# A change to a kernel

A Trainium2 kernel in Tile. Each change is traced through the code before it is run; then its result is given, and at the end why.

## The inputs

From the reference program:

~~~python
D_MODEL = 2048
BATCH = 1
SEQ = 256
DEPTH = 2
CHUNK = 64
N_LEFT_CHUNKS = 8
BAND = (N_LEFT_CHUNKS + 1) * CHUNK
HEAD_DIM = 64
N_HEADS = D_MODEL // HEAD_DIM
D_FF = 4 * D_MODEL
N_A_LAYERS = DEPTH // 2
N_B_LAYERS = DEPTH - N_A_LAYERS
DECAY_LORA = 96
ICLR_LORA = 96
GATE_LORA = 256
REL_CLIP = 256
RMS_EPS = 1e-6
GN_EPS = 64e-5
kernel_name = "rwkv7_yoco_chunk_band_attn_adaln"
_drawn_inputs = setup_inputs
def setup_inputs(seed: int = 0) -> dict:
    key = jax.random.key(seed)
    ks = iter(jax.random.split(key, 64))
    D = D_MODEL
    nrm = lambda shape, s: jax.random.normal(next(ks), shape, jnp.float32) * s
    nA, nB, L = N_A_LAYERS, N_B_LAYERS, DEPTH
    return {
        "x": nrm((BATCH, SEQ, D), 1.0),
        "c": nrm((BATCH, D), 1.0),
        "w_ada": nrm((L, D, 6 * D), 0.5 * D ** -0.5),
        "b_ada": nrm((L, 6 * D), 0.01),
        "g_mix": 1.0 + nrm((L, D), 0.02),
        "g_mlp": 1.0 + nrm((L, D), 0.02),
        "w_up": nrm((L, D, D_FF), D ** -0.5),
        "w_down": nrm((L, D_FF, D), D_FF ** -0.5),
        "rwkv_mu": jax.random.uniform(next(ks), (nA, 6, D), jnp.float32),
        "rwkv_w_r": nrm((nA, D, D), D ** -0.5),
        "rwkv_w_k": nrm((nA, D, D), D ** -0.5),
        "rwkv_w_v": nrm((nA, D, D), D ** -0.5),
        "rwkv_w_o": nrm((nA, D, D), D ** -0.5),
        "rwkv_w0": -1.0 + nrm((nA, D), 0.5),
        "rwkv_w1": nrm((nA, D, DECAY_LORA), D ** -0.5),
        "rwkv_w2": nrm((nA, DECAY_LORA, D), 0.5 * DECAY_LORA ** -0.5),
        "rwkv_a0": nrm((nA, D), 0.5),
        "rwkv_a1": nrm((nA, D, ICLR_LORA), D ** -0.5),
        "rwkv_a2": nrm((nA, ICLR_LORA, D), 0.5 * ICLR_LORA ** -0.5),
        "rwkv_g1": nrm((nA, D, GATE_LORA), D ** -0.5),
        "rwkv_g2": nrm((nA, GATE_LORA, D), GATE_LORA ** -0.5),
        "rwkv_k_k": 0.85 + nrm((nA, D), 0.05),
        "rwkv_k_a": 1.0 + nrm((nA, D), 0.05),
        "rwkv_r_k": nrm((nA, N_HEADS, HEAD_DIM), 0.1),
        "rwkv_ln_w": 1.0 + nrm((nA, D), 0.02),
        "rwkv_ln_b": nrm((nA, D), 0.01),
        "attn_w_q": nrm((nB, D, D), D ** -0.5),
        "attn_w_o": nrm((nB, D, D), D ** -0.5),
        "attn_rel_bias": nrm((nB, N_HEADS, 2 * REL_CLIP + 1), 0.5),
        "w_ada_kv": nrm((D, 2 * D), 0.5 * D ** -0.5),
        "b_ada_kv": nrm((2 * D,), 0.01),
        "g_kv": 1.0 + nrm((D,), 0.02),
        "w_k_shared": nrm((D, D), D ** -0.5),
        "w_v_shared": nrm((D, D), D ** -0.5),
        "g_final": 1.0 + nrm((D,), 0.02),
    }
def setup_inputs(seed=0):
    import zlib
    import numpy as np
    out = dict(_drawn_inputs(seed))
    spreads = {}
    factors = {'g_mix': 5.607,
     'g_mlp': 8.757,
     'rwkv_k_k': 152.824,
     'rwkv_ln_w': 180.298,
     'rwkv_ln_b': 200.0,
     'b_ada_kv': 8.0,
     'g_kv': 53.864,
     'g_final': 24.487,
     'attn_rel_bias': 17.066}
    for name, (base, spread) in spreads.items():
        noise = np.random.default_rng([zlib.crc32(name.encode()), seed]).standard_normal(out[name].shape)
        drawn = base * np.exp(spread * noise) if base else spread * noise
        out[name] = __import__('jax').numpy.asarray(drawn.astype(out[name].dtype))
    for name, factor in factors.items():
        out[name] = (out[name] * factor).astype(out[name].dtype)
    return out
~~~

## The kernel

This version passes the check below. Parts that the changes do not touch are left out, as marked.

~~~python
import math
from contextlib import ExitStack, nullcontext
import numpy as np
import concourse.bacc as _bacc
import concourse.bass as bass
import concourse.tile as tile
from concourse import mybir
from concourse.bass_utils import run_bass_kernel_spmd
F32 = mybir.dt.float32
F32R = mybir.dt.float32r
AF = mybir.ActivationFunctionType
ALU = mybir.AluOpType
AX = mybir.AxisListType
P = 128
D = 2048
T = 256
KT = D // P
DFF = 8192
NQ = 2
FT = DFF // NQ // P
NPAIR = D // P
C = 64
H = C // 2
RMS_EPS = 1e-6
GN_EPS = 64e-5
SCALED = 12
TE = T + 2
HK = 8
VECS = ["g_mix0", "g_mix1", "g_mlp0", "g_mlp1", "g_kv", "g_final",
        "mu0", "mu1", "mu2", "mu3", "mu4", "mu5",
        "w0", "a0", "k_k", "k_a", "r_k", "ln_w", "ln_b"]
VI = {n: i for i, n in enumerate(VECS)}
def _constants():
    i = np.arange(C)
    parts, at = [], {}
    def put(name, a):
        a = np.asarray(a, np.float32)
        if a.shape[0] == C:
            a = np.concatenate([a, a], 0)
        at[name] = (sum(p.shape[1] for p in parts), a.shape[1])
        parts.append(a)
    put("cols", np.tile(np.array([RMS_EPS, GN_EPS, -0.5, 1.0, 1 / 32], np.float32), (P, 1)))
    put("ones", np.ones((P, P)))
    put("ident", np.eye(P))
    strict = (i[:, None] < i[None, :])
    incl = (i[:, None] <= i[None, :])
    put("ui", np.concatenate([strict, incl], 1))
    for l in range(5):
        b = 1 << l
        m = ((i[:, None] // (2 * b) == i[None, :] // (2 * b))
             & (i[:, None] % (2 * b) >= b) & (i[None, :] % (2 * b) < b))
        put(f"lev{l}", np.tile(-m.T[:H, :H].astype(np.float32), (2, 1)))
    put("eye", np.eye(C))
    put("eye_h", np.tile(np.eye(H), (2, 1)))
    p = np.arange(P)
    bones = (p[:, None] // C == p[None, :] // C).astype(np.float32)
    put("bones", bones)
    put("cen", np.eye(C) - 1 / C)
    put("reset", np.tile((np.arange(T) % C != 0).astype(np.float32), (P, 1)))
    return np.concatenate(parts, 1), at
CST, CST_AT = _constants()
QS = [slice(H * i, H * i + H) for i in range(4)]
C_RMS, C_GN, C_MHALF, C_ONE, C_32ND = range(5)
class Pair:
    EARLY = 8
    def __init__(self, body, j, v, tw, ta, tg, e01):
        self.b, self.j, self.v, self.tw, self.ta, self.tg, self.e01 = body, j, v, tw, ta, tg, e01
        self.heads = (slice(0, C), slice(C, P))
    def s(self, name="s", bufs=10):
        return self.b.pw.tile([P, T], F32, tag=name, bufs=bufs, name=name)
    def big(self, name, bufs):
        return self.b.pw.tile([P, 4, P], F32, tag=name, bufs=bufs, name=name)
    @staticmethod
    def ch(t):
        return t.rearrange("p (c t) -> p c t", t=C)
    def each(self, o, lhsT, rhs):
        for c in range(4):
            for K in self.heads:
                self.b.nc.tensor.matmul(o(c)[K], lhsT(c)[K], rhs(c)[K], start=True, stop=True)
    def tiles(self, o, lhsT, rhs, pairs):
        for c in range(4):
            for R, K in pairs:
                self.b.nc.tensor.matmul(o[QS[K], c, :], lhsT[QS[R], c, :], rhs[QS[R], c, :], start=True, stop=True,
                                        tile_position=(H * R, H * K))
    def parts(self, func, src, scale=1.0, eng=None):
        nc, pw = self.b.nc, self.b.pw
        H, L = (pw.tile([P, T], F32R, tag=n, bufs=2, name=n) for n in ("sH", "sL"))
        nc.scalar.activation(H, src, func, scale=scale)
        if func != AF.Copy:
            t = self.s("pt", 2)
            nc.scalar.activation(t, src, func, scale=scale)
            src = t
        (eng or nc.gpsimd).tensor_tensor(out=L, in0=src, in1=H, op=ALU.subtract)
        return H, L
    def head_sums(self, ps, parts):
        for i, t in enumerate(parts):
            self.b.nc.tensor.matmul(ps, self.b.bones, t, start=(i == 0), stop=(i == 1))
    def early(self):
        b, nc, j, k, r, v, s, ch = self.b, self.b.nc, self.j, self.k, self.r, self.v, self.s, self.ch
        pw, vec, cst, e01 = b.pw, b.vec, b.cst, self.e01
        lw = pw.tile([96, 2, P], F32, tag="lw", bufs=2, name="lw")
        nc.sync.dma_start(out=lw, in_=b.d["lora2"][j, :96, 0:2])
        self.lg = pw.tile([P, 2, P], F32, tag="lg", bufs=2, name="lg")
        nc.sync.dma_start(out=self.lg, in_=b.d["lora2"][j, :, 2:4])
        z = b.psm()
        nc.tensor.matmul(z[:, 0:T], lw[:, 0, :], self.tw, start=True, stop=True)
        nc.tensor.matmul(z[:, T:2 * T], lw[:, 1, :], self.ta, start=True, stop=True)
        sw, a = s(), s()
        for o, at, b0 in ((sw, 0, "w0"), (a, T, "a0")):
# ... lines 110 to 118 left out
        yield
        pss = b.psm()[:, :T]
        self.head_sums(pss, sq)
        cum = s()
        nc.vector.tensor_tensor_scan(out=cum, data0=cst("reset"), data1=sw, initial=0.0, op0=ALU.mult, op1=ALU.add)
        e0, e1 = e01[:, :, 0:C], e01[:, :, 1:C + 1]
        nc.scalar.activation(e1, ch(cum), AF.Exp, scale=-1.0)
        e2 = s()
        nc.scalar.activation(e2, cum, AF.Exp)
        self.pc = pw.tile([P, 4, 1], F32, tag="pc", bufs=3, name="pc")
        nc.gpsimd.tensor_copy(self.pc, e01[:, :, C:C + 1])
        yield
        rs, ss, rr = s(), s(), s()
# ... lines 132 to 134 left out
        nc.scalar.activation(rr, rs, AF.Square)
        km = s()
        nc.gpsimd.tensor_scalar(out=km, in0=a, scalar1=-1.0, scalar2=vec("k_a", j), op0=ALU.add, op1=ALU.mult)
        self.bh, self.kh = s("bh", 2), s("kh", 2)
        nc.gpsimd.tensor_tensor(out=self.bh, in0=a, in1=e2, op=ALU.mult)
        yield
        nc.vector.scalar_tensor_tensor(out=rr, in0=rr, scalar=-0.5, in1=ss, op0=ALU.mult, op1=ALU.mult)
        nc.vector.scalar_tensor_tensor(out=rs, in0=rr, scalar=1.5, in1=rs, op0=ALU.add, op1=ALU.mult)
        kk = s()
        nc.vector.scalar_tensor_tensor(out=kk, in0=k, scalar=vec("k_k", j), in1=rs, op0=ALU.mult, op1=ALU.mult)
        nc.vector.scalar_tensor_tensor(out=km, in0=km, scalar=1.0, in1=k, op0=ALU.add, op1=ALU.mult)
        yield
        kr = self.kr = self.big("kr", 3)
        nc.vector.tensor_tensor(out=kr[:, :, 0:C], in0=ch(kk), in1=e0, op=ALU.mult)
        nc.vector.tensor_tensor(out=self.bh, in0=self.bh, in1=kk, op=ALU.mult)
        nc.vector.tensor_tensor(out=kr[:, :, C:P], in0=ch(r), in1=e1, op=ALU.mult)
        rkp = s()
        nc.vector.scalar_tensor_tensor(out=rkp, in0=r, scalar=vec("r_k", j), in1=km, op0=ALU.mult, op1=ALU.mult)
        nc.vector.tensor_tensor(out=self.kh, in0=km, in1=e2, op=ALU.mult)
        rkp = self.parts(AF.Copy, rkp)
        yield
        bk = self.bk = pw.tile([P, 2, 4, C], F32, tag="bk", bufs=3, name="bk")
        pt = b.psm().rearrange("p (a c k) -> p a c k", a=2, c=4)
        self.each(lambda c: pt[:, 0, c, :], lambda c: ch(v)[:, c, :], lambda c: cst("cen"))
        nc.scalar.copy(bk[:, 1], pt[:, 0])
        yield
        pbn = b.psm()[:, :T]
        self.head_sums(pbn, rkp)
        nc.vector.tensor_tensor(out=v, in0=pbn, in1=v, op=ALU.mult)
        yield
    def invert(self):
        b, nc, s, ch, kr, bk, bh, kh = self.b, self.b.nc, self.s, self.ch, self.kr, self.bk, self.bh, self.kh
        cst, pp = b.cst, b.pp
        def every(name):
            return cst(name).unsqueeze(1).to_broadcast([P, 4, H])
        def half(name, bufs):
            return b.pw.tile([P, 4, H], F32, tag=name, bufs=bufs, name=name)
        ui = cst("ui").unsqueeze(1).to_broadcast([P, 4, P])
        pg = pp.tile([P, 4, P], F32, tag="gr", bufs=1, name="gr")
        self.each(lambda c: pg[:, c, :], lambda c: ch(bh)[:, c, :], lambda c: kr[:, c, :])
        da, co, u = half("da", 2), half("co", 2), half("u", 2)
        for i, K in enumerate(QS):
            n = H * (i % 2)
            nc.scalar.copy(da[K], pg[K, :, n:n + H])
        nc.gpsimd.tensor_tensor(out=u, in0=da, in1=every("lev0"), op=ALU.mult)
        for K in QS[::2]:
            nc.scalar.mul(co[K], pg[K, :, H:C], -1.0)
        ba = self.ba = self.big("ba", 2)
        nc.vector.tensor_tensor(out=u, in0=u, in1=every("eye_h"), op=ALU.add)
        nc.vector.tensor_tensor(out=ba[:, :, C:P], in0=pg[:, :, C:P], in1=ui[:, :, C:P], op=ALU.mult)
        ts = []
        for src in (bh, kh):
            t = s()
            nc.gpsimd.tensor_tensor(out=ch(t), in0=ch(src), in1=self.pc.to_broadcast([P, 4, C]), op=ALU.mult)
            ts.append(t)
        yield
        uf = self.u = b.uf[self.j % 2]
        down, up = ((0, 1), (2, 3)), ((1, 1), (3, 3))
        for l in range(1, 6):
            tt_, xs = half("tt", 1), half("xs", 1)
            nc.vector.transpose(out=tt_.rearrange("p c t -> p (c t)"), in_=u.rearrange("p c t -> p (c t)"))
            pi = pp.tile([P, 16, H], F32, tag="iv", bufs=1, name="iv")[:, 0:4, :]
            if l < 5:
                al = half("al", 2)
                nc.gpsimd.tensor_tensor(out=al, in0=da, in1=every(f"lev{l}"), op=ALU.mult)
                self.tiles(pi, al, tt_, [(i, i) for i in range(4)])
                nc.scalar.copy(xs, pi)
            else:
                self.tiles(pi, co, tt_, down)
                for i, K in enumerate(QS):
                    if i % 2:
                        nc.scalar.copy(xs[K], pi[K])
                    nc.gpsimd.tensor_copy(uf[K, :, H * (i % 2):H * (i % 2) + H], tt_[K])
            yield
            pi = pp.tile([P, 16, H], F32, tag="iv", bufs=1, name="iv")[:, 0:4, :]
            if l < 5:
                self.tiles(pi, xs, u, [(i, i) for i in range(4)])
                nc.vector.tensor_tensor(out=u, in0=u, in1=pi, op=ALU.add)
            else:
                self.tiles(pi, u, xs, up)
                for K in QS[1::2]:
                    nc.vector.tensor_copy(uf[K, :, 0:H], pi[K])
            if l == 1:
                pt = b.psm().rearrange("p (a c k) -> p a c k", a=2, c=4)
                for i, t in enumerate(ts):
                    self.each(lambda c: pt[:, i, c, :], lambda c: ch(t)[:, c, :], lambda c: cst("eye"))
                nc.scalar.copy(ba[:, :, 0:C], pt[:, 0])
                nc.scalar.copy(bk[:, 0], pt[:, 1])
            if l == 2:
                pg = pp.tile([P, 4, P], F32, tag="gr", bufs=1, name="gr")
                self.each(lambda c: pg[:, c, :], lambda c: ch(kh)[:, c, :], lambda c: kr[:, c, :])
                mk = self.mk = self.big("mk", 2)
                nc.vector.tensor_tensor(out=mk, in0=pg, in1=ui, op=ALU.mult)
            yield
    def late(self):
        b, nc, j, s, ch, v = self.b, self.b.nc, self.j, self.s, self.ch, self.v
        kr, ba, mk, bk, u, pc, heads = self.kr, self.ba, self.mk, self.bk, self.u, self.pc, self.heads
        pw, pp = b.pw, b.pp
        pyt = pp.tile([P, 2, T], F32, tag="py", bufs=1, name="py")
        py = pyt[:, 0, :]
        ra = self.big("ra", 1)
        zs = None
        for c in range(4):
            pch = pp.tile([P, 2, C], F32, tag="chn", bufs=1, name="chn")
            g = pw.tile([P, C], F32, tag="g", bufs=2, name="g")
            for K in heads:
                nc.tensor.matmul(pch[K, 0, :], mk[K, c, 0:C], bk[K, 1, c, :], start=True, stop=(c == 0))
            if c:
                for K in heads:
                    nc.tensor.matmul(pch[K, 0, :], kr[K, c, 0:C], zs[K, :], start=False, stop=True)
            nc.scalar.copy(g, pch[:, 0, :])
            if c == 0:
                pr = b.psm().rearrange("p (c k) -> p c k", c=4)
                self.each(lambda c: pr[:, c, :], lambda c: u[:, c, :], lambda c: ba[:, c, :])
                nc.scalar.mul(ra, pr, -1.0)
            yield
            if c < 3:
                for K in heads:
                    nc.tensor.matmul(pch[K, 1, :], bk[K, 0, c, :], bk[K, 1, c, :], start=True, stop=False)
                for K in heads:
                    nc.tensor.matmul(pch[K, 1, :], ra[K, c, 0:C], g[K, :], start=False, stop=True)
                zn = pw.tile([P, C], F32, tag="zs", bufs=2, name="zs")
                if c == 0:
                    nc.vector.tensor_copy(zn, pch[:, 1, :])
                else:
                    nc.vector.scalar_tensor_tensor(out=zn, in0=zs, scalar=pc[:, c, :], in1=pch[:, 1, :],
                                                   op0=ALU.mult, op1=ALU.add)
            for K in heads:
                nc.tensor.matmul(ch(py)[K, c, :], bk[K, 1, c, :], mk[K, c, C:P], start=True, stop=False)
            if c:
                for K in heads:
                    nc.tensor.matmul(ch(py)[K, c, :], zs[K, :], kr[K, c, C:P], start=False, stop=False)
            for K in heads:
                nc.tensor.matmul(ch(py)[K, c, :], g[K, :], ra[K, c, C:P], start=False, stop=True)
            if c < 3:
                zs = zn
            else:
                sq = self.parts(AF.Square, py, eng=nc.vector)
            yield
        var, pg = pyt[:, 1, :], pyt[:, 1, :]
        self.head_sums(var, sq)
        rg = s("sl", 3)
        nc.scalar.activation(rg, var, AF.Ln, scale=1.0 / C, bias=b.col(C_GN))
        nc.scalar.activation(rg, rg, AF.Exp, scale=-0.5)
        nc.vector.scalar_tensor_tensor(out=rg, in0=py, scalar=b.vec("ln_w", j), in1=rg, op0=ALU.mult, op1=ALU.mult)
        yield
        for i in range(2):
            nc.tensor.matmul(pg, self.lg[:, i, :], self.tg[:, i, :], start=(i == 0), stop=(i == 1))
        nc.vector.scalar_tensor_tensor(out=rg, in0=v, scalar=b.vec("ln_b", j), in1=rg, op0=ALU.add, op1=ALU.add)
        nc.vector.tensor_tensor(out=v, in0=pg, in1=rg, op=ALU.mult)
        yield
class Body:
    RAW_BUFS = 6
    MLP_RING = 6
    ATT_RING = 2
    W_BUFS = 3
    SLOTS = 11
    DRAIN_STEPS = (14, 14, 16)
    ADA_SLOTS = (1, 2, 4, 6, 8, 9)
    def __init__(self, ctx, tc, d):
        self.tc, self.nc, self.d, self.ctx = tc, tc.nc, d, ctx
    def cst(self, name, rows=slice(None)):
        o, n = CST_AT[name]
        return self.csts[rows, o:o + n]
    def col(self, i, rows=slice(None)):
        o, _ = CST_AT["cols"]
        return self.csts[rows, o + i:o + i + 1]
    def vec(self, name, kt=None):
        i = VI[name]
        return self.vecs[:, i, :] if kt is None else self.vecs[:, i, kt:kt + 1]
    def raw(self, src, shape=None, ring=None):
        pool, tag, bufs = ring or (self.wp, "raw", self.RAW_BUFS)
        t = pool.tile([P, HK * P], F32, tag=tag, bufs=bufs, name=tag)
        if shape is not None:
            t = t.rearrange("p (a b) -> p a b", a=shape)
        self.nc.sync.dma_start(out=t, in_=src)
        return t
    def halves(self, raw, lo=0):
        nc = self.nc
        H = self.wp.tile([P, HK, P], F32R, tag="wH", bufs=self.W_BUFS, name="wH")
        L = self.wp.tile([P, HK, P], F32R, tag="wL", bufs=self.W_BUFS, name="wL")
        Hf, Lf = (t.rearrange("p a b -> p (a b)")[:, lo:] for t in (H, L))
        raw = raw[:, lo:]
        nc.scalar.copy(Hf, raw)
        self.nhalf += 1
        eng = nc.gpsimd if self.pool_every and self.nhalf % self.pool_every == 0 else nc.vector
        eng.tensor_tensor(out=Lf, in0=raw, in1=Hf, op=ALU.subtract)
        return H, L
    def weight_part(self, src, lo, hi):
        half, at = lo // HK * HK * P, lo % HK * P
        t = self.wp.tile([P, HK * P], F32, tag="raw", bufs=self.RAW_BUFS, name="raw")
        n = at if hi == KT else 0
        self.nc.sync.dma_start(out=t[:, n:], in_=src[:, half + n:half + HK * P])
        return [self.halves(t, n)] * (KT // HK)
    def weight(self, src):
        return [self.halves(self.raw(src[:, i * HK * P:(i + 1) * HK * P])) for i in range(KT // HK)]
    def proj(self, ps, w, a, kts=(0, KT), first=True, last=True):
        nc = self.nc
        for kt in range(*kts):
            H, L = w[kt // HK]
            i = kt % HK
            nc.tensor.matmul(ps, H[:, i, :], a(kt)[:, 0, :], start=(first and kt == 0), stop=False)
            nc.tensor.matmul(ps, H[:, i, :], a(kt)[:, 1, :], start=False, stop=False)
            ins = nc.tensor.matmul(ps, L[:, i, :], a(kt)[:, 0, :], start=False, stop=(last and kt == KT - 1))
        return ins.ins
    def proj2(self, ps, w, a, kts=(0, KT), first=True, last=True):
        nc = self.nc
        for kt in range(*kts):
            H, L = w[kt // HK]
            i = kt % HK
            nc.tensor.matmul(ps, H[:, i, :], a(kt), start=(first and kt == 0), stop=False)
            ins = nc.tensor.matmul(ps[:, 0, :], L[:, i, :], a(kt)[:, 0, :], start=False,
                                   stop=(last and kt == KT - 1))
        return ins.ins
    def new_hl(self):
        return self.hp.tile([P, KT, 2, TE], F32R, tag="aHL", bufs=2, name="aHL")
    def ada_src(self, layer, part):
        if layer == "kv":
            at, w = 2 * 96 + 16 * part, self.d["w_ada_kv"]
        else:
            at, w = 96 * layer + 16 * part, self.d["w_ada"][layer]
        return w[:, part * D:(part + 1) * D], self.bada[:, at:at + KT]
    def ada_work(self, layer, part):
# ... lines 358 to 361 left out
        for half in range(KT // HK):
            self.fin(HK)
            acc = self.wp.tile([P, n_], F32, tag="acc", bufs=1, name="acc")
# ... lines 365 to 376 left out
    def ada_sum(self, acc, dst, half, bias):
        nc = self.nc
        ps = self.psm()[:, :HK]
        for n in range(HK):
            for g in range(0, P, 32):
                nc.tensor.matmul(ps[g:g + 32, n:n + 1], acc[:, n * P + g:n * P + g + 32], self.col(C_ONE),
                                 start=True, stop=True, tile_position=(0, g))
            if n == HK - 1:
                o = slice(half * HK, (half + 1) * HK)
                nc.vector.tensor_tensor(out=dst[:, o], in0=ps, in1=bias[:, o], op=ALU.add)
            yield
    def fin(self, n):
        for _ in range(n):
            next(self.fins, None)
    def ada_all(self):
        for layer, part in [(0, 2), (0, 4), (0, 3), (0, 5), ("kv", 1), ("kv", 0),
                            (1, 1), (1, 0), (1, 2), (1, 4), (1, 3), (1, 5)]:
            yield from self.ada_work(layer, part)
            self.ada_done.add((layer, part))
    def mark(self):
        dve = self.nc.vector.engine
        self.after = next(i for i in reversed(self.nc.cur_bb.bb.instructions) if i.engine == dve)
    def ada(self, n=1):
        with self.tc.issue_after(self.after) if self.after is not None else nullcontext():
            for _ in range(n):
                next(self.adas, None)
    def last_pe(self):
        pe = self.nc.tensor.engine
        return next(i for i in reversed(self.nc.cur_bb.bb.instructions) if i.engine == pe)
    def ada_need(self, *keys):
        while not all(k in self.ada_done for k in keys):
            next(self.adas, None)
        self.fin(HK)
    def gain(self, g, key):
        t = self.gains[g] = self.gp.tile([P, KT], F32, name=f"gain_{g}")
        self.nc.vector.scalar_tensor_tensor(out=t, in0=self.mods[key], scalar=1.0, in1=self.vec(g),
                                            op0=ALU.add, op1=ALU.mult)
        return t
    def ss_reset(self):
        self.ss = self.np.tile([P, T], F32, tag="ss", bufs=1, name="ss")
    def ss_add(self, x, n, eng=None):
        nc = self.nc
        if n == 0:
            nc.scalar.activation(self.ss, x, AF.Square)
        else:
            sq = self.scr[:, n % 2, :]
            nc.scalar.activation(sq, x, AF.Square)
            (eng or nc.gpsimd).tensor_tensor(out=self.ss, in0=self.ss, in1=sq, op=ALU.add)
    def rstd(self, ps=None):
        nc = self.nc
        if ps is None:
            ps = self.psm()[:, :T]
            nc.tensor.matmul(ps, self.cst("ones"), self.ss, start=True, stop=True)
        v, u = (self.scr[:, i, :] for i in (2, 3))
        nc.vector.tensor_scalar(out=v, in0=ps, scalar1=1.0 / D, scalar2=RMS_EPS, op0=ALU.mult, op1=ALU.add)
        y = self.np.tile([P, T], F32, tag="rstd", bufs=1, name="rstd")
# ... lines 433 to 438 left out
    def scaled(self, hl, n, x, gain):
        nc = self.nc
        H, L = hl[:, n, 0, 0:T], hl[:, n, 1, 0:T]
        g = gain[:, n:n + 1]
        nc.scalar.activation(H, x, AF.Copy, scale=g)
        nc.vector.scalar_tensor_tensor(out=L, in0=x, scalar=g, in1=H, op0=ALU.mult, op1=ALU.subtract)
    def normed(self, hl, g, rstd, gain, sh):
        nc = self.nc
        ns = range(4 * g, 4 * g + 4)
        t = self.scr
        nc.vector.tensor_tensor(out=t, in0=self.x[:, 4 * g:4 * g + 4, :],
                                in1=rstd.unsqueeze(1).to_broadcast([P, 4, T]), op=ALU.mult)
        for i, n in enumerate(ns):
            for o in (hl[:, n, 0, 0:T], t[:, i, :]):
                nc.scalar.activation(o, t[:, i, :], AF.Identity, scale=gain[:, n:n + 1], bias=sh[:, n:n + 1])
        nc.vector.tensor_tensor(out=hl[:, 4 * g:4 * g + 4, 1, 0:T], in0=t, in1=hl[:, 4 * g:4 * g + 4, 0, 0:T],
                                op=ALU.subtract)
    def shift_col(self, hl, sh):
        nc = self.nc
        H, L = hl[:, :, 0, :], hl[:, :, 1, :]
        s = sh.unsqueeze(2).to_broadcast([P, KT, TE - T])
        nc.scalar.copy(H[:, :, T:TE], s)
        nc.vector.tensor_tensor(out=L[:, :, T:TE], in0=s, in1=H[:, :, T:TE], op=ALU.subtract)
    def split(self, hl, n, src, eng=None):
        nc = self.nc
        H, L = hl[:, n, 0, 0:T], hl[:, n, 1, 0:T]
        nc.scalar.copy(H, src)
        (eng or nc.vector).tensor_tensor(out=L, in0=src, in1=H, op=ALU.subtract)
    def run(self):
        nc, tc, d = self.nc, self.tc, self.d
        ctx = self.ctx
        gp = self.gp = ctx.enter_context(tc.tile_pool(name="gp", bufs=1))
        self.wp = ctx.enter_context(tc.tile_pool(name="wp", bufs=2))
        nc.scalar.preload_act_table_set("natural_log_exp_and_others")
        self.hp = ctx.enter_context(tc.tile_pool(name="hp", bufs=2))
        self.csts = gp.tile([P, CST.shape[1]], F32, name="csts")
        self.vecs = gp.tile([P, len(VECS), KT], F32, name="vecs")
        self.bada = gp.tile([P, 2 * 96 + 32], F32, name="bada")
        self.ct = gp.tile([P, KT], F32, name="ct")
        nc.scalar.dma_start(out=self.ct, in_=d["c"])
        self.mods, self.gains = {}, {}
        for layer in (0, 1, "kv"):
            for part in range(2 if layer == "kv" else 6):
                self.mods[(layer, part)] = gp.tile([P, KT], F32, name=f"mod_{layer}_{part}")
        self.nhalf, self.pool_every = 0, 0
        self.after = None
        self.lazy, self.fins, self.ada_ring = False, iter(()), None
        self.ada_done = set()
        self.adas = self.ada_all()
        sv, sp = ExitStack(), ExitStack()
        v = self.layer_a(sv, sp)
        with ExitStack() as st:
            self.np = st.enter_context(tc.tile_pool(name="npl", bufs=1, side="right", reuse_waits="tile"))
            xp = st.enter_context(tc.tile_pool(name="xp", bufs=1, side="right", reuse_waits="tile"))
            self.scr = self.np.tile([P, 4, T], F32, name="scr")
            self.x = xp.tile([P, KT, T], F32, name="x")
# ... lines 495 to 500 left out
            with ExitStack() as s2:
                pp = s2.enter_context(tc.tile_pool(name="ps_m0", bufs=2, space=bass.MemoryType.PSUM, reuse_waits="tile"))
                self.psm = lambda: pp.tile([P, 512], F32, tag="m", bufs=2, name="m")
                hkv = self.mlp(s2, pp, 0, hl, (0, 3), "g_kv", ("kv", 1), ("kv", 0))
            with ExitStack() as s2:
                pp = s2.enter_context(tc.tile_pool(name="ps_at", bufs=2, space=bass.MemoryType.PSUM, reuse_waits="tile"))
                self.psm = lambda: pp.tile([P, 512], F32, tag="m", bufs=1, name="m")
# ... lines 508 to 510 left out
            with ExitStack() as s2:
                pp = s2.enter_context(tc.tile_pool(name="ps_m1", bufs=2, space=bass.MemoryType.PSUM, reuse_waits="tile"))
                self.psm = lambda: pp.tile([P, 512], F32, tag="m", bufs=2, name="m")
                self.mlp(s2, pp, 1, hl, (1, 3), None, None, None)
                r = self.rstd()
                for lo in range(0, KT, 4):
                    x = self.x[:, lo:lo + 4, :]
                    nc.vector.tensor_tensor(out=x, in0=x, in1=r.unsqueeze(1).to_broadcast([P, 4, T]), op=ALU.mult)
                    (nc.scalar if lo % 8 else nc.sync).dma_start(out=d["out"][:, lo:lo + 4, :], in_=x)
    def layer_a(self, st, sp):
        nc, tc, d = self.nc, self.tc, self.d
        pa = st.enter_context(tc.tile_pool(name="pa", bufs=1))
        v = pa.tile([P, KT, T], F32, name="v")
        tw = pa.tile([96, T], F32, name="tw")
        ta = pa.tile([96, T], F32, name="ta")
        tg = pa.tile([P, 2, T], F32, name="tg")
        with ExitStack() as s1:
            pp = s1.enter_context(tc.tile_pool(name="ps_a", bufs=2, space=bass.MemoryType.PSUM))
            self.psm = lambda: pp.tile([P, 512], F32, tag="m", bufs=1, name="m")
            s2 = s1.enter_context(ExitStack())
            ph = s2.enter_context(tc.tile_pool(name="ph", bufs=1))
            s3 = s2.enter_context(ExitStack())
            pb = self.np = s3.enter_context(tc.tile_pool(name="pb", bufs=1))
            self.scr = pb.tile([P, 4, T], F32, name="scr")
            h = ph.tile([P, KT, T + 1], F32, name="h")
            first = CST_AT["ident"][0]
            for q in range(4):
                nc.sync.dma_start(out=h[:, 4 * q:4 * q + 4, 1:T + 1], in_=d["x"][:, 4 * q:4 * q + 4, :])
            nc.scalar.dma_start(out=self.csts[:, :first], in_=d["cst"][:, :first])
            nc.scalar.dma_start(out=self.bada, in_=d["b_ada"])
            nc.scalar.dma_start(out=self.vecs, in_=d["vecs"])
            crep = pb.tile([P, KT, 32], F32, name="crep")
            nc.vector.tensor_copy(crep, self.ct.unsqueeze(2).to_broadcast([P, KT, 32]))
            nc.vector.memset(h[:, :, 0:1], 0.0)
            gain = self.gp.tile([P, KT], F32, name="gain_g_mix0")
            def ada_load(m):
                raws = {}
                for part in (1, 0):
                    for a in range(KT // HK):
                        raw = raws[part, a] = pb.tile([P, HK, P], F32, tag="rawa", bufs=6, name="rawa")
                        nc.sync.dma_start(out=raw, in_=d["w_ada0"][m, part, a])
                return raws
            def ada_products(m):
                raws = ada_load(m) if m else raws0
                ps = self.psm().rearrange("p (i n) -> p i n", i=4)
                for part in (1, 0):
                    for kt in range(KT):
                        g = 32 * (kt % 4)
                        nc.tensor.matmul(ps[g:g + 32, part, :], crep[:, kt, :], raws[part, kt // HK][:, kt % HK, :],
                                         start=(part == 1 and kt < 4), stop=(part == 0 and kt >= KT - 4),
                                         tile_position=(0, g))
                t = pb.tile([P, 2, P], F32, tag="adat", bufs=1, name="adat")
                nc.scalar.copy(t, ps[:, 0:2, :])
                return ps[:, 2, :], t
            def ada_vectors(m, sums):
                ps, t = sums
                for part in range(2):
                    for g in range(0, P, 32):
                        nc.tensor.matmul(ps[g:g + 32, part:part + 1], t[:, part, g:g + 32], self.col(C_32ND),
                                         start=True, stop=True, tile_position=(0, g))
                o = slice(m, m + 1)
                for part in (1, 0):
                    bias = self.ada_src(0, part)[1]
# ... lines 574 to 578 left out
            pss = pp.tile([P, 2, T], F32, tag="t", bufs=1, name="t")[:, 0, :]
            for n in range(KT):
# ... lines 581 to 583 left out
                else:
                    nc.scalar.activation(sq, x, AF.Square)
                nc.tensor.matmul(pss, self.cst("ones"), sq, start=(n == 0), stop=(n == KT - 1))
            ada_vectors(0, ada_products(0))
            r = self.rstd(pss)
            def diff(n):
                xx = ph.tile([P, T], F32, tag="xx", bufs=2, name="xx")
                (nc.gpsimd if n > 1 else nc.vector).tensor_tensor(out=xx, in0=h[:, n, 0:T], in1=h[:, n, 1:T + 1],
                                                                  op=ALU.subtract)
                return xx
            def behind():
                return tc.issue_after(self.last_pe())
            def mixed(m, n, xx):
                t = ph.tile([P, T], F32, tag="mix", bufs=4, name="mix")
                nc.vector.scalar_tensor_tensor(out=t, in0=xx, scalar=self.vec(f"mu{m}", n),
                                               in1=h[:, n, 1:T + 1], op0=ALU.mult, op1=ALU.add)
                return t
            xv, xk = self.new_hl(), self.new_hl()
            pv = [pp.tile([P, 2, T], F32, tag=f"v{i}", bufs=1, name=f"v{i}") for i in range(4)]
            pl = [pp.tile([P, 2, T], F32, tag=f"l{i}", bufs=1, name=f"l{i}") for i in range(2)]
            def v_part_weight(n):
                return self.halves(self.raw(d["w_v"][n // 4, n % 4])) if n < KT else None
            def v_part(g, i, tag="t"):
                H, L = self.v_next
                ps = pp.tile([P, 2, T], F32, tag=tag, bufs=1, name="t")
                for k in range(2):
                    for kt in range(4):
                        j = 2 * kt + k
                        a, b = (xv[:, 4 * g + kt, i, 0:T] for i in range(2))
                        nc.tensor.matmul(ps[:, k, :], H[:, j, :], a, start=(j == 0), stop=False)
                        nc.tensor.matmul(ps[:, k, :], H[:, j, :], b, start=False, stop=False)
                        nc.tensor.matmul(ps[:, k, :], L[:, j, :], a, start=False, stop=(j == 7))
# ... lines 616 to 621 left out
            for n in range(KT):
                lw = pb.tile([P, 448], F32, tag="lw1", bufs=3, name="lw1")
# ... lines 624 to 637 left out
                H, L = self.halves(raw)
# ... lines 639 to 681 left out
        with ExitStack() as s1:
            pw = self.pw = s1.enter_context(tc.tile_pool(name="pw", bufs=1, reuse_waits="tile"))
            pp = self.pp = sp.enter_context(tc.tile_pool(name="ps_b", bufs=1, space=bass.MemoryType.PSUM,
                                                         reuse_waits="tile"))
            self.psm = lambda: pp.tile([P, 512], F32, tag="ms", bufs=2, name="ms")
            e01 = [pw.tile([P, 4, C + 1], F32, name=f"e01_{i}") for i in range(2)]
            self.bones = pw.tile([P, P], F32R, name="bones")
            self.uf = [pw.tile([P, 4, C], F32, name=f"uf_{i}") for i in range(2)]
# ... lines 690 to 694 left out
            def proj_steps(pr):
                for dst, hl in (("k", xk), ("r", xr)):
# ... lines 697 to 699 left out
                    ps = pp.tile([P, 2, T], F32, tag="pj", bufs=2, name="pj")
                    for kt in range(KT):
                        self.proj2(ps, w, lambda kt: hl[:, kt, :, 0:T], (kt, kt + 1))
                        if kt == KT - 1:
                            t = pw.tile([P, T], F32, tag=dst, bufs=2, name=dst)
# ... lines 705 to 708 left out
            def out_steps():
# ... lines 710 to 712 left out
                for n, lo, hi in todo + [(n, 0, HK) for n in range(4, 8)]:
                    if n % 2 == 0 and lo == 0:
                        tag = ("pj", "pj", "gr", "iv")[n // 2]
                        ps = pp.tile([P, 2 * T], F32, tag=tag, bufs=1 + (tag == "pj"), name="o")
# ... lines 717 to 755 left out
    def out_proj(self, pp, wname, hl, gate, g, sc, sh, begun=()):
# ... lines 757 to 761 left out
        for n0 in range(0, KT, 2):
            sums = []
            self.mark()
            for n in (n0, n0 + 1):
# ... lines 766 to 772 left out
                else:
                    ps = pp.tile([P, 2, T], F32, tag="pj", bufs=2, name="pj")
# ... lines 775 to 790 left out
    def mlp(self, st, pp, layer, hl, up_sh, g, sc, sh):
        nc, tc, d = self.nc, self.tc, self.d
        hp = st.enter_context(tc.tile_pool(name=f"hid{layer}", bufs=1, reuse_waits="tile"))
# ... lines 794 to 796 left out
        for q in range(NQ):
            hid = []
            for f in range(FT):
# ... lines 800 to 802 left out
                ps = pp.tile([P, 2, T], F32, tag="pj", bufs=3, name="pj")
                t = hp.tile([P, T], F32, tag="t", bufs=2, name="t")
# ... lines 805 to 817 left out
                if f < FT - KT:
                    h = hp.tile([P, 2, T], F32R, tag="hHL", bufs=FT - KT + 1, name="hHL")
# ... lines 820 to 839 left out
            for n in range(KT):
                self.mark()
                ps = pp.tile([P, 2, T], F32, tag="pj", bufs=3, name="pj")
# ... lines 843 to 865 left out
    def ada_tick(self, layer):
        self.nticks = getattr(self, "nticks", 0) + 1
        self.ada(2 if self.nticks % 2 == 0 else 1)
    def attention(self, st, pp, hkv):
        nc, tc, d = self.nc, self.tc, self.d
        pk = st.enter_context(tc.tile_pool(name="pat", bufs=1, reuse_waits="tile"))
        self.ada_ring = (pk, "rawt", self.ATT_RING)
        ks = pk.tile([P, KT, T], F32, name="ks")
        vt = pk.tile([P, KT, 2, P], F32, name="vt")
        full = self.new_hl()
        def project(wsrc, hl, dst, ada, between=()):
            between = iter(between)
            self.mark()
            w = self.weight(wsrc)
            ps = pp.tile([P, 2, T], F32, tag="pj", bufs=2, name="pj")
            for kt in range(0, KT, 4):
                ins = self.proj2(ps, w, lambda kt: hl[:, kt, :, 0:T], (kt, kt + 4))
                with tc.issue_after(ins):
                    next(between, lambda: None)()
            nc.scalar.copy(dst, ps[:, 0, :])
            nc.vector.tensor_tensor(out=dst, in0=ps[:, 1, :], in1=dst, op=ALU.add)
            self.ada(ada)
        self.ada_need((1, 1), (1, 0))
        gain = self.gain("g_mix1", (1, 1))
        for j in range(KT):
            if j < SCALED:
                self.mark()
                w = self.weight(d["w_k_shared"][j])
                ps = pp.tile([P, 2, T], F32, tag="pj", bufs=2, name="pj").rearrange("p i t -> p (i t)")
# ... lines 895 to 897 left out
                b = pk.tile([P, 1], F32, tag="b", bufs=2, name="b")
# ... lines 899 to 911 left out
        def token_major(j, t):
            pt = self.psm().rearrange("p (a b) -> p a b", b=P)
            for tt in range(2):
                nc.tensor.transpose(pt[:, tt, :], t[:, tt * P:(tt + 1) * P], self.cst("ident"))
            nc.scalar.copy(vt[:, j, :, :], pt[:, 0:2, :])
        none = lambda: None
        turn = none
        for j in range(KT):
            t = pk.tile([P, T], F32, tag="vf", bufs=2, name="vf")
# ... lines 921 to 926 left out
        def scores(j, q):
            out = []
            for hd in range(2):
                K = slice(C * hd, C * hd + C)
                bias = pk.tile([P, 384], F32, tag="bias", bufs=4, name="bias")
# ... lines 932 to 934 left out
                S = pp.tile([P, 512], F32, tag="S", bufs=2, name="S")
                nc.tensor.matmul(S[:, 0:P], q[K, 0:P], ks[K, j, 0:P], start=True, stop=True)
                nc.tensor.matmul(S[:, P:384], q[K, P:T], ks[K, j, :], start=True, stop=True)
                s = pk.tile([P, 384], F32, tag="s", bufs=4, name="s")
                nc.vector.scalar_tensor_tensor(out=s, in0=S[:, 0:384], scalar=C ** -0.5, in1=bias,
                                               op0=ALU.mult, op1=ALU.add)
                m = pk.tile([P, 4], F32, tag="mx", bufs=4, name="mx")
# ... lines 942 to 951 left out
        def weighted(j, probs):
            po = pp.tile([P, T], F32, tag="po", bufs=1, name="po")
            sTs = []
            for s in probs:
                pT = pp.tile([P, 512], F32, tag="pT", bufs=2, name="pT")
                for i in range(3):
                    nc.tensor.transpose(pT[:, i * P:(i + 1) * P], s[:, i * P:(i + 1) * P], self.cst("ident"))
                sT = pk.tile([P, 384], F32, tag="sT", bufs=2, name="sT")
# ... lines 960 to 962 left out
            for hd, sT in enumerate(sTs):
                K = slice(C * hd, C * hd + C)
# ... lines 965 to 969 left out
        for j in range(KT + 2):
            last = weighted(j - 2, probs.pop(j - 2)) if j >= 2 else iter(())
            def score():
                if 0 < j <= KT:
                    probs[j - 1] = scores(j - 1, qs.pop(j - 1))
            step = lambda: next(last, None)
            if j < KT:
                qs[j] = pk.tile([P, T], F32, tag="q", bufs=3, name="q")
# ... lines 978 to 982 left out
def _cols(a):
    return np.ascontiguousarray(np.asarray(a).reshape(-1, KT, P).transpose(2, 0, 1))
def _pack(w):
    w = np.asarray(w)
    kb, nb = w.shape[0] // D, w.shape[1] // P
    w = w.reshape(kb, KT, P, nb, P).transpose(0, 3, 2, 1, 4)
    return np.ascontiguousarray(w).reshape(kb * nb, P, D)
# ... lines 990 to 1031 left out
def build(arrays):
    nc = _bacc.Bacc("TRN2", target_bir_lowering=False, num_devices=1)
    d = {n: nc.dram_tensor(n, a.shape, F32, kind="ExternalInput").ap() for n, a in arrays.items()}
    d["out"] = nc.dram_tensor("out", (P, KT, T), F32, kind="ExternalOutput").ap()
    with tile.TileContext(nc) as tc, ExitStack() as ctx:
        Body(ctx, tc, d).run()
    if not nc.is_finalized():
        nc.finalize()
    return nc
def kernel(**inputs):
    arrays = _arrange(**inputs)
    nc = build(arrays)
    r = run_bass_kernel_spmd(nc, [arrays], core_ids=[0])
    out = np.asarray(r.results[0]["out"])
    return out.transpose(1, 0, 2).reshape(D, T).T[None].copy()
~~~

## The check

Each version is built for the chip and then run in the instruction-level simulator with its race detector on. The run must end, and the outputs must be finite and agree with the reference within bounds. A version can fail by a data race, a semaphore race, a deadlock, NaN or inf, wrong values, a read of memory that it has not written, or a refusal by the build. The simulator fills memory that was never written with NaN and refuses most reads of bytes that still belong to an earlier tile. Tile gives a tile its slot at its first write; tiles of one tag take their slots in the order in which the code first writes them, while other ready work may be reordered; a deadlock over slots is found when the kernel is built.

## Change 1, to the kernel above

~~~diff
--- before.py
+++ after.py
@@ -65,7 +65,8 @@
     EARLY = 8
     def __init__(self, body, j, v, tw, ta, tg, e01):
         self.b, self.j, self.v, self.tw, self.ta, self.tg, self.e01 = body, j, v, tw, ta, tg, e01
-        self.heads = (slice(0, C), slice(C, P))
+        A, B = slice(0, C), slice(C, P)
+        self.heads = ((0, A, B), (1, B, A))
     def s(self, name="s", bufs=10):
         return self.b.pw.tile([P, T], F32, tag=name, bufs=bufs, name=name)
     def big(self, name, bufs):
@@ -73,10 +74,8 @@
     @staticmethod
     def ch(t):
         return t.rearrange("p (c t) -> p c t", t=C)
-    def each(self, o, lhsT, rhs):
-        for c in range(4):
-            for K in self.heads:
-                self.b.nc.tensor.matmul(o(c)[K], lhsT(c)[K], rhs(c)[K], start=True, stop=True)
+    def block(self, i, c):
+        return self.bkh[self.heads[i][1], c, i:i + 2, :].rearrange("p a t -> p (a t)")
     def tiles(self, o, lhsT, rhs, pairs):
         for c in range(4):
             for R, K in pairs:
@@ -135,8 +134,11 @@
         nc.scalar.activation(rr, rs, AF.Square)
         km = s()
         nc.gpsimd.tensor_scalar(out=km, in0=a, scalar1=-1.0, scalar2=vec("k_a", j), op0=ALU.add, op1=ALU.mult)
-        self.bh, self.kh = s("bh", 2), s("kh", 2)
-        nc.gpsimd.tensor_tensor(out=self.bh, in0=a, in1=e2, op=ALU.mult)
+        bh = s()
+        nc.gpsimd.tensor_tensor(out=bh, in0=a, in1=e2, op=ALU.mult)
+        self.dg = pw.tile([P, 4, C], F32, tag="dg", bufs=1, name="dg")
+        nc.gpsimd.tensor_tensor(out=self.dg, in0=cst("eye").unsqueeze(1).to_broadcast([P, 4, C]),
+                                in1=self.pc.to_broadcast([P, 4, C]), op=ALU.mult)
         yield
         nc.vector.scalar_tensor_tensor(out=rr, in0=rr, scalar=-0.5, in1=ss, op0=ALU.mult, op1=ALU.mult)
         nc.vector.scalar_tensor_tensor(out=rs, in0=rr, scalar=1.5, in1=rs, op0=ALU.add, op1=ALU.mult)
@@ -146,47 +148,52 @@
         yield
         kr = self.kr = self.big("kr", 3)
         nc.vector.tensor_tensor(out=kr[:, :, 0:C], in0=ch(kk), in1=e0, op=ALU.mult)
-        nc.vector.tensor_tensor(out=self.bh, in0=self.bh, in1=kk, op=ALU.mult)
+        bkh = self.bkh = pw.tile([P, 4, 3, C], F32, tag="bkh", bufs=1, name="bkh")
+        nc.vector.tensor_tensor(out=bkh[:, :, 0, :], in0=ch(bh), in1=ch(kk), op=ALU.mult)
+        nc.scalar.copy(bkh[C:P, :, 2, :], bkh[C:P, :, 0, :])
         nc.vector.tensor_tensor(out=kr[:, :, C:P], in0=ch(r), in1=e1, op=ALU.mult)
         rkp = s()
         nc.vector.scalar_tensor_tensor(out=rkp, in0=r, scalar=vec("r_k", j), in1=km, op0=ALU.mult, op1=ALU.mult)
-        nc.vector.tensor_tensor(out=self.kh, in0=km, in1=e2, op=ALU.mult)
+        nc.vector.tensor_tensor(out=bkh[:, :, 1, :], in0=ch(km), in1=ch(e2), op=ALU.mult)
         rkp = self.parts(AF.Copy, rkp)
         yield
-        bk = self.bk = pw.tile([P, 2, 4, C], F32, tag="bk", bufs=3, name="bk")
-        pt = b.psm().rearrange("p (a c k) -> p a c k", a=2, c=4)
-        self.each(lambda c: pt[:, 0, c, :], lambda c: ch(v)[:, c, :], lambda c: cst("cen"))
-        nc.scalar.copy(bk[:, 1], pt[:, 0])
+        G = self.G = pw.tile([P, 2, 4, C], F32, tag="G", bufs=2, name="G")
+        pt = b.psm().rearrange("p (a c k) -> p a c k", a=2, c=4)[:, 0]
+        for c in range(4):
+            for i, K, S in self.heads:
+                nc.tensor.matmul(pt[S, c, :], ch(v)[K, c, :], cst("cen")[K], start=True, stop=True)
+        for i, K, S in self.heads:
+            nc.scalar.copy(G[S, i], pt[S])
         yield
         pbn = b.psm()[:, :T]
         self.head_sums(pbn, rkp)
         nc.vector.tensor_tensor(out=v, in0=pbn, in1=v, op=ALU.mult)
         yield
     def invert(self):
-        b, nc, s, ch, kr, bk, bh, kh = self.b, self.b.nc, self.s, self.ch, self.kr, self.bk, self.bh, self.kh
+        b, nc, s, ch, kr = self.b, self.b.nc, self.s, self.ch, self.kr
         cst, pp = b.cst, b.pp
         def every(name):
             return cst(name).unsqueeze(1).to_broadcast([P, 4, H])
         def half(name, bufs):
             return b.pw.tile([P, 4, H], F32, tag=name, bufs=bufs, name=name)
         ui = cst("ui").unsqueeze(1).to_broadcast([P, 4, P])
-        pg = pp.tile([P, 4, P], F32, tag="gr", bufs=1, name="gr")
-        self.each(lambda c: pg[:, c, :], lambda c: ch(bh)[:, c, :], lambda c: kr[:, c, :])
+        X = self.X = b.pw.tile([P, 2, 4, 3, C], F32, tag="X", bufs=2, name="X")
+        pg = [pp.tile([P, 4, P], F32, tag="gr", bufs=1, name="gr"), b.psm().rearrange("p (c k) -> p c k", c=4)]
+        for c in range(4):
+            for i, K, S in self.heads:
+                nc.tensor.matmul(pg[i][:, c, :], self.block(i, c), kr[K, c, :], start=True, stop=True)
         da, co, u = half("da", 2), half("co", 2), half("u", 2)
         for i, K in enumerate(QS):
             n = H * (i % 2)
-            nc.scalar.copy(da[K], pg[K, :, n:n + H])
+            nc.scalar.copy(da[K], pg[i // 2][K, :, n:n + H])
         nc.gpsimd.tensor_tensor(out=u, in0=da, in1=every("lev0"), op=ALU.mult)
-        for K in QS[::2]:
-            nc.scalar.mul(co[K], pg[K, :, H:C], -1.0)
-        ba = self.ba = self.big("ba", 2)
+        for i in range(2):
+            K = QS[2 * i]
+            nc.scalar.mul(co[K], pg[i][K, :, H:C], -1.0)
         nc.vector.tensor_tensor(out=u, in0=u, in1=every("eye_h"), op=ALU.add)
-        nc.vector.tensor_tensor(out=ba[:, :, C:P], in0=pg[:, :, C:P], in1=ui[:, :, C:P], op=ALU.mult)
-        ts = []
-        for src in (bh, kh):
-            t = s()
-            nc.gpsimd.tensor_tensor(out=ch(t), in0=ch(src), in1=self.pc.to_broadcast([P, 4, C]), op=ALU.mult)
-            ts.append(t)
+        for i in range(2):
+            nc.vector.tensor_tensor(out=X[:, i, :, 0:2, :].rearrange("p c a t -> p c (a t)"), in0=pg[i], in1=ui,
+                                    op=ALU.mult)
         yield
         uf = self.u = b.uf[self.j % 2]
         down, up = ((0, 1), (2, 3)), ((1, 1), (3, 3))
@@ -213,59 +220,53 @@
             else:
                 self.tiles(pi, u, xs, up)
                 for K in QS[1::2]:
-                    nc.vector.tensor_copy(uf[K, :, 0:H], pi[K])
+                    nc.scalar.copy(uf[K, :, 0:H], pi[K])
             if l == 1:
                 pt = b.psm().rearrange("p (a c k) -> p a c k", a=2, c=4)
-                for i, t in enumerate(ts):
-                    self.each(lambda c: pt[:, i, c, :], lambda c: ch(t)[:, c, :], lambda c: cst("eye"))
-                nc.scalar.copy(ba[:, :, 0:C], pt[:, 0])
-                nc.scalar.copy(bk[:, 0], pt[:, 1])
-            if l == 2:
-                pg = pp.tile([P, 4, P], F32, tag="gr", bufs=1, name="gr")
-                self.each(lambda c: pg[:, c, :], lambda c: ch(kh)[:, c, :], lambda c: kr[:, c, :])
-                mk = self.mk = self.big("mk", 2)
-                nc.vector.tensor_tensor(out=mk, in0=pg, in1=ui, op=ALU.mult)
+                for c in range(4):
+                    for i, K, S in self.heads:
+                        nc.tensor.matmul(pt[:, i, c, :], self.block(i, c), self.dg[K, c, :], start=True, stop=True)
+                nc.scalar.copy(X[:, :, :, 2, :], pt)
             yield
     def late(self):
         b, nc, j, s, ch, v = self.b, self.b.nc, self.j, self.s, self.ch, self.v
-        kr, ba, mk, bk, u, pc, heads = self.kr, self.ba, self.mk, self.bk, self.u, self.pc, self.heads
+        kr, X, G, u, pc, heads = self.kr, self.X, self.G, self.u, self.pc, self.heads
         pw, pp = b.pw, b.pp
         pyt = pp.tile([P, 2, T], F32, tag="py", bufs=1, name="py")
         py = pyt[:, 0, :]
-        ra = self.big("ra", 1)
         zs = None
         for c in range(4):
             pch = pp.tile([P, 2, C], F32, tag="chn", bufs=1, name="chn")
-            g = pw.tile([P, C], F32, tag="g", bufs=2, name="g")
-            for K in heads:
-                nc.tensor.matmul(pch[K, 0, :], mk[K, c, 0:C], bk[K, 1, c, :], start=True, stop=(c == 0))
+            for i, K, S in heads:
+                nc.tensor.matmul(pch[K, 0, :], X[S, i, c, 0, :], G[S, i, c, :], start=True, stop=(c == 0))
             if c:
-                for K in heads:
+                for i, K, S in heads:
                     nc.tensor.matmul(pch[K, 0, :], kr[K, c, 0:C], zs[K, :], start=False, stop=True)
-            nc.scalar.copy(g, pch[:, 0, :])
-            if c == 0:
+            for i, K, S in heads:
+                nc.scalar.copy(G[K, i, c, :], pch[K, 0, :])
+            if c:
+                for i, K, S in heads:
+                    nc.tensor.matmul(ch(py)[K, c, :], zs[K, :], kr[K, c, C:P], start=True, stop=False)
+            else:
                 pr = b.psm().rearrange("p (c k) -> p c k", c=4)
-                self.each(lambda c: pr[:, c, :], lambda c: u[:, c, :], lambda c: ba[:, c, :])
-                nc.scalar.mul(ra, pr, -1.0)
+                for n in range(4):
+                    for i, K, S in heads:
+                        nc.tensor.matmul(pr[K, n, :], u[K, n, :], X[K, i, n, 1:3, :].rearrange("p a t -> p (a t)"),
+                                         start=True, stop=True)
+                for i, K, S in heads:
+                    nc.scalar.mul(X[K, i, :, 1:3, :].rearrange("p c a t -> p c (a t)"), pr[K], -1.0)
             yield
             if c < 3:
-                for K in heads:
-                    nc.tensor.matmul(pch[K, 1, :], bk[K, 0, c, :], bk[K, 1, c, :], start=True, stop=False)
-                for K in heads:
-                    nc.tensor.matmul(pch[K, 1, :], ra[K, c, 0:C], g[K, :], start=False, stop=True)
+                for i, K, S in heads:
+                    nc.tensor.matmul(pch[K, 1, :], X[:, i, c, 2, :], G[:, i, c, :], start=True, stop=True)
                 zn = pw.tile([P, C], F32, tag="zs", bufs=2, name="zs")
                 if c == 0:
-                    nc.vector.tensor_copy(zn, pch[:, 1, :])
+                    nc.scalar.copy(zn, pch[:, 1, :])
                 else:
                     nc.vector.scalar_tensor_tensor(out=zn, in0=zs, scalar=pc[:, c, :], in1=pch[:, 1, :],
                                                    op0=ALU.mult, op1=ALU.add)
-            for K in heads:
-                nc.tensor.matmul(ch(py)[K, c, :], bk[K, 1, c, :], mk[K, c, C:P], start=True, stop=False)
-            if c:
-                for K in heads:
-                    nc.tensor.matmul(ch(py)[K, c, :], zs[K, :], kr[K, c, C:P], start=False, stop=False)
-            for K in heads:
-                nc.tensor.matmul(ch(py)[K, c, :], g[K, :], ra[K, c, C:P], start=False, stop=True)
+            for i, K, S in heads:
+                nc.tensor.matmul(ch(py)[K, c, :], G[:, i, c, :], X[:, i, c, 1, :], start=(c == 0), stop=True)
             if c < 3:
                 zs = zn
             else:
~~~

### Trace

1. Hunks in order.
- `heads` becomes (0,A,B),(1,B,A): index i, own half K, other half S.
- `each` removed; `block(i,c)` = `bkh[K, c, i:i+2, :]`, 64 partitions by 128 columns.
- `bh` moves to tag "s"; new `dg` [P,4,C], bufs=1, GpSimd.
- New `bkh` [P,4,3,C], bufs=1; `G` [P,2,4,C], bufs=2, replaces `bk`; the "cen" matmuls write `pt[S]` from rows K.
- `invert`: `X` [P,2,4,3,C], bufs=2; `pg` becomes two PSUM tiles ("gr", "ms"); `ba`, `ts` removed.
- `uf` copy moves to ScalarE; l==1 uses `block` times `dg`; l==2 and `mk` removed.
- `late`: `ra`, `g` removed; full 128-row matmuls over `X` and `G`; the `py` group is opened before a yield.

2. Is `bkh` written wherever `block` reads? Slot 0 (bh·kk) and slot 1 (km·e2) are written on all partitions, slot 2 on `C:P`. Head 0 reads partitions 0:64, slots 0,1 = [b,k]. Head 1 reads 64:128, slots 1,2 = [k,b]. All written. So `pg[0]` has b rows at 0:64 and k rows at 64:128; `pg[1]` the reverse: b at K, k at S for both heads.

3. Values. `da[QS[i]]` reads `pg[i//2]` at QS[i], inside K, the b rows. `co` reads QS[0] of `pg[0]`, QS[2] of `pg[1]`: as before. `ui` is duplicated over both halves by `put`, so X[K,i,c,1] is old `ba[C:P]`, X[S,i,c,0:2] is old `mk`. `block.T @ diag(pc)` gives X[K,i,c,2] = old `ba[0:C]`, X[S,i,c,2] = old `bk[:,0]`. `pr` takes slots 1:3 and returns -u·slots into the same places: slot 1 is old `ra[C:P]`, slot 2 old `ra[0:C]`. `X[:,i,c,2].T @ G[:,i,c]` = ra·g + bk0·vc, and the `py` matmul = g·ra + vc·mk. Both equal the old sums. `G[S,i]` is written in `early`, `G[K,i,c]` in trip c before its full read. The algebra holds.

4. Slot counts. `bkh` and `dg` have bufs=1 where `bh`, `kh` had 2. Last reader is l==1 of `invert` of pair j; the first write for j+1 lies in `early`. `G` has 2 where `bk` had 3, and lives from `early` to trip 3 of `late`. The driver that interleaves the generators (within lines 717 to 755) is left out, so the slot order cannot be traced. SBUF per partition: removed bh 2, kh 2, bk 6, ba 4, mk 4, ra 2, g 0.5 = 20.5 KiB; added dg 1, bkh 3, G 4, X 12 = 20 KiB. No growth. PSUM tags are unchanged: ms 2, pj 2, gr, iv, py, chn = 8 banks. Every new `psm()` tile is read out within its own step.

5. Written-bits of `py`. The Trainium skill, "PSUM — Partial Sum Buffer", states that a start matmul clears the bits of the whole bank on the quadrants it writes. Trip 1: start on K columns 64:128, yield, then accumulate with `start=False`. Between them this generator writes only the "chn" bank; `var` in the same bank comes after trip 3. With bufs=1 no other pair owns "py". Trip 0 uses `start=True, stop=True`. Earlier chunks keep their data. In `pch`, column group 0 is copied into `G` before group 1 starts, the matmul depending on that copy. Closed.

6. Row tiles and banks. The same page states that different row tiles may not access one bank at the same time, that software must synchronise them, and that the measured collision is per bank and quadrant. Each new matmul pair is taken in turn.
- "cen": head 0 rows 0:64 writes quadrants 2,3; head 1 rows 64:128 writes quadrants 0,1. Disjoint quadrants, and fixed across c.
- `pg[i]`: 128 output partitions, head 0 to "gr", head 1 to "ms": separate banks. This is the purpose of the list.
- `pr[K]`: rows K to quadrants K, disjoint.

7. The l==1 block. `pt = b.psm().rearrange("p (a c k) -> p a c k", a=2, c=4)` is one tile of 512 fp32, one bank. The line `nc.tensor.matmul(pt[:, i, c, :], self.block(i, c), self.dg[K, c, :], start=True, stop=True)` has 128 stationary columns, so writes all 128 partitions. c=0, i=0: rows 0:64, bytes 0 to 256. c=0, i=1: rows 64:128, bytes 1024 to 1280. c=3: bytes 768 to 1024, then 1792 to 2048. Eight back-to-back matmuls alternate between two row tiles into the same bank and the same four quadrants. Is anything between them? Nothing: inputs `bkh` and `dg` have been ready since `early`, no other engine sits between, and two TensorE instructions get queue order only. The Trainium skill, "TensorE: Matmul & The Clock Gate", states that matmuls on distinct row groups run concurrently. The old `each` sent rows K to partitions K only, so the row tiles never shared a quadrant. This is a new bank conflict between row tiles, at disjoint columns, in the first `invert`, on every schedule.

8. Remaining places in `late`. `pch[K,0]` is started from rows S, then accumulated from rows K. Order for c=1: (rows B to A), (rows A to B), (rows A to A), (rows B to B). The first and third write quadrants 0,1 of one bank from different row tiles; the second and fourth likewise for quadrants 2,3, with no wait between. A second conflict of the same kind, met later than step 7. The `py` group from rows K followed by a 128-row matmul waits on the ScalarE copy into `G`, a different tiling mode, and is later still.

9. Legality. ScalarE reads PSUM and writes SBUF on equal partitions starting at 0, 32, 64 or 96; GpSimd touches SBUF only (`dg`). The merges "(a t)" cover contiguous slots. Start partitions of both matmul inputs agree: K with K, S with S. `X` write has one PSUM input. No operand is refused on the printed lines.

10. Weighing. Values, coverage and space close. The slot counts of step 4 could give a build-time deadlock, which would come first, but that rests on unseen lines and is only possible. The conflict of step 7 follows from printed lines alone and precedes that of step 8. The forecast is a PSUM bank conflict between row tiles at l==1, reported as a data race; a refusal of it at build is the less likely form.

Verdict before the run: it fails with a data race (chance of passing: 14 in 100).

### Result

The version failed with a data race.

~~~text
PsumBankConflict: PSUM bank conflict (core 0): PE WRITE(ms_2879) and the earlier PE WRITE(ms_2879) both use PSUM bank 2, partitions 0-31, and nothing orders them: the earlier instruction is PE instruction #1654 and engine PE is only synchronized with PE instructions through #1644. PSUM collision: two Tensor Engine matmuls from different row tiles (stationary operands at SBUF partitions 0 and 64, tiling mode 64x128) write the same PSUM bank quadrant (partitions 0-127 and 0-127) without ordering. The PE array runs different row tiles of one tiling mode concurrently; on trn2 this is NRT error 1004 (PSUM_COLLISION) at 4 or more fp32 columns per matmul and silently wrong sums at 1-2 columns.
Prior Instruction I-2880 :  PE Matmult wait:S[DVE_49]>=305 out=[dt.float32@ms_2879_set:[[512, 128], [1, 64]]] in=[dt.float32@dg_2667_set:[[256, 64], [1, 64]], dt.float32@bkh_2704_set:[[768, 64], [1, 128]]] start_tensor_calc=True stop_tensor_calc=True tile_size=(64, 128) tile_position=(0, 0) 
Current Instruction I-2881 :  PE Matmult out=[dt.float32@ms_2879_set+256:[[512, 128], [1, 64]]] in=[dt.float32@dg_2667_set+16384:[[256, 64], [1, 64]], dt.float32@bkh_2704_set+49216:[[768, 64], [1, 128]]] start_tensor_calc=True stop_tensor_calc=True tile_size=(64, 128) tile_position=(64, 0) 
~~~

## Trying a fix

Step 7 found this fault: ms_2879 is `pt`, and I-2880 and I-2881 are i=0 and i=1 at c=0, with `bkh` rows at partitions 0 and 64 and no PE wait after #1644. Each head needs its own bank, as `pg` has. Step 8's `pch[K, 0, :]` needs a wait between row tiles.

~~~diff
--- before.py
+++ after.py
@@ -223,9 +223,10 @@
                     nc.scalar.copy(uf[K, :, 0:H], pi[K])
             if l == 1:
-                pt = b.psm().rearrange("p (a c k) -> p a c k", a=2, c=4)
+                pt = [pp.tile([P, 4, P], F32, tag="gr", bufs=1, name="gr"), b.psm().rearrange("p (c k) -> p c k", c=4)]
                 for c in range(4):
                     for i, K, S in self.heads:
-                        nc.tensor.matmul(pt[:, i, c, :], self.block(i, c), self.dg[K, c, :], start=True, stop=True)
-                nc.scalar.copy(X[:, :, :, 2, :], pt)
+                        nc.tensor.matmul(pt[i][:, c, 0:C], self.block(i, c), self.dg[K, c, :], start=True, stop=True)
+                for i in range(2):
+                    nc.scalar.copy(X[:, i, :, 2, :], pt[i][:, :, 0:C])
             yield
     def late(self):
@@ -239,10 +240,12 @@
             pch = pp.tile([P, 2, C], F32, tag="chn", bufs=1, name="chn")
             for i, K, S in heads:
-                nc.tensor.matmul(pch[K, 0, :], X[S, i, c, 0, :], G[S, i, c, :], start=True, stop=(c == 0))
+                nc.tensor.matmul(pch[K, 0, :], X[S, i, c, 0, :], G[S, i, c, :], start=True, stop=True)
+            for i, K, S in heads:
+                nc.scalar.copy(G[K, i, c, :], pch[K, 0, :])
             if c:
                 for i, K, S in heads:
-                    nc.tensor.matmul(pch[K, 0, :], kr[K, c, 0:C], zs[K, :], start=False, stop=True)
-            for i, K, S in heads:
-                nc.scalar.copy(G[K, i, c, :], pch[K, 0, :])
+                    nc.tensor.matmul(pch[K, 0, :], kr[K, c, 0:C], zs[K, :], start=True, stop=True)
+                for i, K, S in heads:
+                    nc.vector.tensor_tensor(out=G[K, i, c, :], in0=pch[K, 0, :], in1=G[K, i, c, :], op=ALU.add)
             if c:
                 for i, K, S in heads:
~~~

At l==1 head 0 writes only "gr" and head 1 only "ms". In `late` the second product overwrites bytes that ScalarE has just read, so it waits for the first; VectorE adds it to `G` before the full-row matmuls. PSUM and SBUF totals stay unchanged, and "gr" is free after the first `invert` step. The remaining risks are the `py` bank, written by 64-row and then 128-row matmuls, which are different tiling modes, and the slot order in the left-out driver. Chance of passing: 80 in 100.

The patched version passed the check.

The run confirms both hunks together; no chip ran it, and neither hunk was tested alone. It cures the fault. In `late` the sum in `pch[K, 0, :]` is no longer accumulated in PSUM: for c>0 the `kr` product waits on ScalarE's copy, and VectorE adds it. The `py` sum still accumulates in PSUM. "No PE wait after #1644" is wrong: I-2880 waits on `S[DVE_49]>=305`, and #1644 is the last PE instruction that PE is synchronised with. The driver's slot order lies in left-out lines and could not be traced; the build of the patched version found no deadlock over slots.

## Why change 1 failed

The deciding rule is in the message and in the Trainium skill, "PSUM — Partial Sum Buffer": different row tiles of one tiling mode must not write one bank quadrant unordered, even at disjoint columns. The earlier kernel's `each` sent rows K to partitions K only, so its row tiles never shared a quadrant.

A chip would be harmed: at 64 columns per matmul, both sources give error 1004.

The trace in hindsight. The forecast was right, and step 7 decided it. The build settles what step 4 left open, since it found no deadlock over slots, and bears out step 9, since it refused no operand.

The failing run stopped in `invert`, so the conflict of step 8 was not reached. The patched version orders those writes as well and passes, but no run shows step 8's conflict by itself. The algebra of step 3 is borne out by the patched version, whose outputs agree with the reference.

To carry over. When a change widens a 64-row matmul's output to all 128 partitions, or moves it to the other partition half, list the row tile, bank and quadrants of each neighbouring matmul. Two row tiles of one tiling mode must not write one bank quadrant unordered, whatever their columns: give them separate banks or quadrants, or a wait between them.
